# A change to a kernel

A Trainium2 kernel in raw Bass. Each change is traced through the code before it is run; then its result is given, and at the end why.

## The inputs

From the reference program:

~~~python
D_MODEL = 2048
BATCH = 1
SEQ = 256
DEPTH = 1
D_MIX = D_MODEL
D_RNN = D_MIX // 2
RNN_BLOCKS = 16
RNN_BLOCK = D_RNN // RNN_BLOCKS
CONV_WIDTH = 4
LRU_C = 8.0
MLA_HEADS = 8
QK_NOPE = 128
QK_ROPE = 64
V_HEAD = 128
D_ATT = MLA_HEADS * V_HEAD
Q_LORA = 512
KV_LORA = 512
ROPE_THETA = 10000.0
Q_BLOCK = 128
EPS = 1e-6
IN_SPLITS = (D_RNN, D_RNN, Q_LORA, KV_LORA, QK_ROPE, D_ATT)
D_IN = D_RNN + D_RNN + Q_LORA + KV_LORA + QK_ROPE + D_ATT
ADA_SCALE = 0.5
DEPTH_2 = 2
CHUNK = 64
N_A_LAYERS = DEPTH_2 // 2
N_B_LAYERS = DEPTH_2 - N_A_LAYERS
HEAD_DIM = 128
A_HEADS = D_MODEL // (2 * HEAD_DIM)
A_QK_WIDTH = A_HEADS * 2 * HEAD_DIM
A_V_WIDTH = A_HEADS * 2 * HEAD_DIM
B_HEADS = D_MODEL // HEAD_DIM
B_WIDTH = B_HEADS * HEAD_DIM
ROT_DIM = HEAD_DIM // 4
ROPE_THETA_2 = 500000.0
D_FF = 256 * ((8 * D_MODEL // 3 + 255) // 256)
CONV_WIDTH_2 = 3
_drawn_inputs = setup_inputs
def setup_inputs(seed=0):
    out = dict(first_inputs(seed))
    for name, value in second_inputs(seed + 1).items():
        if name != "x":
            out[name + "_2"] = value
    return out
def setup_inputs(seed=0):
    import zlib
    import numpy as np
    out = dict(_drawn_inputs(seed))
    spreads = {}
    factors = {'conv_b': 4.911,
     'b_rg_a': 25.26,
     'b_rg_x': 8.0,
     'q_a_norm': 8.0,
     'kv_a_norm': 8.0,
     'q_norm_nope': 8.0,
     'q_norm_rope': 8.0,
     'k_norm_nope': 8.0,
     'k_norm_rope': 8.0,
     'ffn_norm_g_2': 3.305,
     'a_q_norm_g_2': 3.837,
     'a_k_norm_g_2': 4.109,
     'a_lambda_k2_2': 44.482,
     'a_subln_g_2': 3.412,
     'kv_norm_g_2': 16.426,
     'ffn_conv_b_2': 8.0}
    for name, (base, spread) in spreads.items():
        noise = np.random.default_rng([zlib.crc32(name.encode()), seed]).standard_normal(out[name].shape)
        drawn = base * np.exp(spread * noise) if base else spread * noise
        out[name] = __import__('jax').numpy.asarray(drawn.astype(out[name].dtype))
    for name, factor in factors.items():
        out[name] = (out[name] * factor).astype(out[name].dtype)
    return out
~~~

## The kernel

This version passes the check below. Parts that the changes do not touch are left out, as marked.

~~~python
from contextlib import ExitStack, contextmanager
import numpy as np
import concourse.bass as bass
from concourse import mybir
F32 = mybir.dt.float32
F32R = mybir.dt.float32r
BF16 = mybir.dt.bfloat16
I32 = mybir.dt.int32
ALU = mybir.AluOpType
ACT = mybir.ActivationFunctionType
AX_X = mybir.AxisListType.X
LN_EXP = "natural_log_exp_and_others"
P = 128
TOK = 256
# ... lines 15 to 42 left out
UK = 4
RING = 4
ADA_PARTS = [(0, 2), (2, 2), (4, 2), (6, 2), (8, 4), (12, 2), (14, 2)]
# ... lines 46 to 60 left out
ONE_RING, ONE_SPACE = 8, RING * UK * 512
ONE_SPAN, _at = [], 0
for _n in range(ONE_UNITS):
    _lora = _n < XR_AT and not any(q <= _n < q + 8 for q in QUARTER_AT)
    _size = LORA_COLS if _lora else UK * 256
    if _n == ONE_UNITS - 8:
        _at = ONE_SPACE // 2
    if _at + _size > ONE_SPACE:
# ... lines 69 to 84 left out
VEC = {}
# ... lines 86 to 118 left out
        self.sem, self.n, self.turn, self.per = sem, 0, None, 0
# ... lines 120 to 137 left out
class Tallies:
    def __init__(self, sems):
# ... lines 140 to 149 left out
        self.raw_in, self.unit_split = slots[:RING], slots[RING:]
# ... lines 151 to 161 left out
    def turns(self, eng, count, **per):
        names = SEMAPHORES + [f"{name}{s}" for name in ("raw_in", "unit_split") for s in range(RING)]
        with eng.Fori(0, count) as i:
            start = [t.n for t in self.all]
            for t, name in zip(self.all, names):
                t.turn, t.per = i, per.get(name, 0)
            yield i
            moved = {name: t.n - n for name, t, n in zip(names, self.all, start) if t.n != n}
            assert moved == {k: v for k, v in per.items() if v}, f"a turn moves {moved}"
            for t, n in zip(self.all, start):
                t.n, t.turn = n + t.per * count, None
def splits(units):
    return {f"unit_split{s}": units // RING for s in range(RING)}
FIRST_SEMAPHORES = (
    ["zeroed", "ada_used", "mod_ready", "mod_read", "xm_ready", "half_out", "half_added", "lora_read", "w1_used",
     "one_turned_ready", "one_turned_read", "one_sums_ready", "one_sums_read", "one_sq_ready", "one_rs_ready",
     "one_scores_ready", "one_scores_read", "one_mixed_ready", "one_mixed_read", "one_heads_out", "rgw_zeroed", "pack_in",
     "ada_product"]
    + [f"ada_in{s}" for s in range(ADA_RING)] + [f"w1_in{s}" for s in range(ONE_RING)]
    + [f"bank_read{b}" for b in range(4)] + [f"gate_in{s}" for s in range(RING)])
class FirstBlock:
    def __init__(self, sems):
        (self.zeroed, self.ada_used, self.mod_ready, self.mod_read, self.xm_ready, self.half_out, self.half_added, self.lora_read, self.w1_used,
         self.turned_ready, self.turned_read, self.sums_ready, self.sums_read, self.sq_ready, self.rs_ready,
         self.scores_ready, self.scores_read, self.mixed_ready, self.mixed_read, self.heads_out, self.rgw_zeroed,
         self.pack_in, self.ada_product, *slots) = [Tally(s) for s in sems]
        self.ada_in, slots = slots[:ADA_RING], slots[ADA_RING:]
        self.w1_in, slots = slots[:ONE_RING], slots[ONE_RING:]
        self.bank_read, self.gate_in = slots[:4], slots[4:]
def ada_on_tensor(n):
    return n % KT >= ADA_SHARED.get(n // KT, KT)
def ada_taken(n):
    mine = ada_on_tensor(n)
    return sum(1 for m in range(n + 1) if ada_on_tensor(m) == mine)
N_VECTORS = len(VEC_ROWS) - 1 + 2 + 3 + 1
FIRST_PACK = 6
# ... lines 198 to 204 stand in the diff
        at = VEC[name]
        if name in ("q_norm_rope", "k_norm_rope"):
            for e in range(2):
                yield at // P, (at % P, 1, e * ROPE), t[name]
            continue
        src = t[name]
        if name == "conv_w":
            src = src.rearrange("l j (f p) -> (l j f) p", p=P)
        elif len(src.shape) == 1:
            src = src.rearrange("(f p) -> f p", p=P)
        else:
            src = src.rearrange("l (f p) -> (l f) p", p=P)
        yield at // P, (at % P, rows, 0), src
    for first, src in ((VEC_CONV_W, t["ffn_conv_w_2"].rearrange("l j (f p) -> (l j f) p", p=P)),
                       (VEC_CONV_B, t["ffn_conv_b_2"].rearrange("l (f p) -> (l f) p", p=P))):
        done, rows = 0, src.shape[0]
        while done < rows:
            n = min(rows - done, P - (first + done) % P)
            yield (first + done) // P, ((first + done) % P, n, 0), src[done:done + n, :]
            done += n
def program(nc, t, out, consts):
    ctx = ExitStack()
    with ctx:
        sems = [ctx.enter_context(nc.semaphore(n)) for n in SEMAPHORES]
        sems += [ctx.enter_context(nc.semaphore(f"{name}{s}")) for name in ("raw_in", "unit_split") for s in range(RING)]
        first_sems = [ctx.enter_context(nc.semaphore(n)) for n in FIRST_SEMAPHORES]
        def flat(tile):
            return tile.rearrange("p a b -> p (a b)")
        def sb(name, shape, dt=F32):
            return ctx.enter_context(nc.sbuf_tensor(name, [P, *shape], dt))
        def begin_at(name, step):
            skip = (step - nc.sbuf_base) % 256
            if skip:
                sb(name, [skip // 4])
# ... lines 239 to 246 stand in the diff
        epsc, tiny = sb("epsc", [1]), sb("tiny", [1])
        identb = sb("identb", [P], BF16)
        causalb = sb("causalb", [P], BF16)
        chunkb = sb("chunkb", [P], BF16)
        vcol = sb("vcol", [PACKS * P])
        mod = sb("mod", [48])
        cosA, sinA = sb("cosA", [TOK]), sb("sinA", [TOK])
        sp8 = sb("sp8", [3, 8])
        small = sb("small", [48])
        S = [sb(f"S{e}", [2, TOK]) for e in range(2)]
        positions = S[0].bitcast(I32)
        LR = nc.alloc_sbuf_tensor_at("LR", [P, 2, 2, 3 * P], F32R, offset=nc.sbuf_base - 4 * TOK * 4)
        sq = [sb(f"sq{e}", [2, TOK]) for e in range(2)]
        rs = sb("rs", [2, TOK])
# ... lines 261 to 270 stand in the diff
        half = nc.alloc_sbuf_tensor_at("half", [P, KT, TOK], F32, offset=xs_at + KT * TOK * 4)
        gate_sum = nc.alloc_sbuf_tensor_at("gate_sum", [P, GATE_COLS], F32, offset=xs_at + KT * TOK * 4)
        ys = nc.alloc_sbuf_tensor_at("ys", [P, GROUP, 2 * TOK], F32R, offset=base)
        class Overlay:
            def __init__(self, prefix, start):
                self.prefix, self.at = prefix, start
            def __call__(self, name, shape, dt=F32):
# ... lines 278 to 286 stand in the diff
        xc = nc.alloc_sbuf_tensor_at("xc", [P, 4, 2, TOK], F32, offset=base + 8 * TOK * 4)
        ri = nc.alloc_sbuf_tensor_at("ri", [P, 4, 2, 2 * TOK], F32, offset=base + 16 * TOK * 4)
        o = Overlay("pro_", tail)
        xrow = o("xrow", [2, D])
        ada = o("ada", [2 * D])
        packs = o("packs", [PACKS, P])
        o = Overlay("one_", tail)
        rgw = o("rgw", [2, 8, P])
        p1 = [o(f"p{e}", [3 * P]) for e in range(2)]
        pT1 = [o(f"pT{e}", [3 * P]) for e in range(2)]
        qn, kn = o("qn", [8, TOK]), o("kn", [8, TOK])
        v1 = o("v", [2, HEADS * V_DIM])
        qpe = o("qpe", [4, TOK])
        ssq = sb("ssq", [2, TOK])
        rx, rxT = sb("rx", [TOK]), sb("rxT", [2])
        kpe = sb("kpe", [TOK])
        cos1, sin1 = sb("cos1", [TOK]), sb("sin1", [TOK])
        xrp = sb("xrp", [2, 3 + TOK])
        ones_r = sb("ones_r", [P], F32R)
        tri_r = sb("tri_r", [P], F32R)
        o = Overlay("two_", tail)
        qA, kA, vA = o("q", [2, TOK]), o("k", [2, TOK]), o("v", [2, TOK])
        pA, wA, wTA = o("p", [2, 3 * P]), o("w", [3 * P]), o("wT", [3 * P])
        oA = o("o", [2, TOK])
        qturn, kturn = o("qturn", [2, TOK]), o("kturn", [2, TOK])
        o = Overlay("three_", tail)
        LB = [o(f"L{e}", [3 * P]) for e in range(2)]
# ... lines 314 to 320 stand in the diff
        ob = [o(f"ob{e}", [2, TOK]) for e in range(2)]
        acc = [ctx.enter_context(nc.psum_tensor(f"acc{b}", [P, 2, 512], F32)) for b in range(2)]
        sums = ctx.enter_context(nc.psum_tensor("sums", [P, 512], F32))
# ... lines 324 to 329 stand in the diff
        def bank(b):
            return acc[b // 2][:, b % 2, :]
        def unit_tiles(n):
            return w1[:, ONE_SPAN[n][0]:ONE_SPAN[n][0] + UK * 256].rearrange("p (k n) -> p k n", k=UK)
        def lora_rows(n):
            return w1[:, ONE_SPAN[n][0]:ONE_SPAN[n][0] + LORA_COLS]
        def col(name, k=0):
            at = VEC[name] + k
            return vcol[:, at:at + 1]
        def both(tile):
            return tile[:, :].unsqueeze(1).to_broadcast([P, 2, TOK])
        def two(bank):
            return bank[:, :].rearrange("p (a b) -> p a b", a=2)
        block = ctx.enter_context(nc.Block())
        @block.sync
        def _(sp):
            T = Tallies(sems)
            F = FirstBlock(first_sems)
            unit = [FIRST_SLOT]
            def load(*pieces):
                s = unit[0] % RING
                if unit[0] < RING + FIRST_SLOT:
                    sp.wait_ge(T.gate_used.sem, GATE_LOADS - RING + s + 1)
                else:
                    sp.wait_ge(*T.unit_split[s].next())
                unit[0] += 1
                for to, src in pieces:
                    sp.dma_start(to(raw[:, s, :]), src).then_inc(T.raw_in[s].sem, UNIT // len(pieces))
            def tiles(w, row, cols, rows=UK):
                return w[row:row + rows * P, cols].rearrange("(k p) n -> p k n", p=P)
            def whole(slot):
                return slot.rearrange("p (k n) -> p k n", k=UK)
            def pair(w, cols, blocks=KT, row=0):
                for k in range(0, blocks, UK):
                    n = min(UK, blocks - k)
                    load((lambda slot, n=n: slot[:, 0:n * 256].rearrange("p (k n) -> p k n", k=n),
                          tiles(w, row + k * P, cols, n)))
# ... lines 367 to 371 left out
            def ada_load(part, r):
                n = ada_loads[0]
                ada_loads[0] += 1
                k0, kn = ADA_PARTS[part]
# ... lines 376 to 378 left out
                sp.dma_start(aring[:, n % ADA_RING, 0:2 * kn * P].rearrange("p (s c) -> p s c", s=2),
                             w_ada[r * P:(r + 1) * P, 0:2 * D].rearrange("p (s c) -> p s c", s=2)[:, :, k0 * P:(k0 + kn) * P])\
# ... lines 381 to 392 left out
            def pair_load(col0, u):
                one_load((unit_tiles, tiles(w_in, u * UK * P, slice(col0, col0 + 256))))
            def quarter_load(i, u):
                pair_load((XR + 256 * i) if i < 4 else (GR + 256 * (i - 4)), u)
            def gate_load():
                n = gate_loads[0]
                gate_loads[0] += 1
                if n >= RING:
                    sp.wait_ge(T.gate_used.sem, n - RING + 1)
                r, c = n % KT, 2 * D + (n // KT) * GATE_COLS
                sp.dma_start(raw[:, n % RING, :], w_ada[r * P:(r + 1) * P, c:c + GATE_COLS])\
                  .then_inc(F.gate_in[n % RING].sem, 16)
# ... lines 405 to 439 left out
            for m, name in enumerate(("w_rg_a", "w_rg_x")):
                for b in range(2):
                    r = slice(64 * b, 64 * b + 64)
# ... lines 443 to 463 left out
            def output_product(w, row=0, blocks=KT):
                per = 2 * -(-blocks // UK)
                with T.turns(sp, 4, **splits(per)) as i:
                    for e in range(2):
                        pair(w, bass.ds(i * 512 + e * 256, 256), blocks, row)
            def woven_product(w):
                for rows in (range(0, KT - UK, UK), range(KT - UK, KT, UK)):
                    for e in range(2):
                        for k in rows:
                            load((whole, tiles(w, k * P, slice(e * 256, e * 256 + 256))))
# ... lines 474 to 477 left out
            for n in range(8):
                cols = slice(n * 256, (n + 1) * 256)
                pair(w_out, cols)
# ... lines 481 to 492 left out
                for e in range(2):
                    for part in range(3):
                        pair(qkv, bass.ds(i * 512 + (part * D + e * 256), 256))
            woven_product(t["a_w_o_2"][0])
            ffn(0)
            for w, at in ((t["b_w_kv_2"], 0), (t["b_w_kv_2"], D), (t["b_w_q_2"][0], 0)):
                with T.turns(sp, B_HEADS // 4, **splits(8)) as i:
                    for e in range(2):
                        pair(w, bass.ds(i * 512 + (at + e * 256), 256))
            woven_product(t["b_w_o_2"][0])
            ffn(1)
        @block.gpsimd
        def _(pool):
            F = FirstBlock(first_sems)
            for k0, kn in ADA_PARTS:
                pool.memset(ada[:, 2 * P * k0:2 * P * (k0 + kn)], 0.0).then_inc(F.zeroed.sem, 1)
            pool.wait_ge(F.turned_ready.sem, 1 + KT // 4 + 1)
            pool.memset(rgw[:, :, :, :], 0.0).then_inc(F.rgw_zeroed.sem, 1)
        @block.tensor
        def _(pe):
            T = Tallies(sems)
            F = FirstBlock(first_sems)
            units, pairs = [FIRST_SLOT], [0]
            def next_acc():
                a = acc[pairs[0] % 2]
                if pairs[0] >= 2:
                    pe.wait_ge(*T.acc_read.next())
                else:
                    take(2 * pairs[0], 2 * pairs[0] + 1)
                pairs[0] += 1
                return a
            def unit_product(a, right, k0, blocks, before=None, tokens_out=False):
                s = units[0] % RING
                units[0] += 1
                pe.wait_ge(*T.unit_split[s].next())
# ... lines 528 to 543 stand in the diff
            def pair(right, blocks=KT, before=None, after=None, acc_wait=True, tokens_out=False):
                a = next_acc()
                for n, k0 in enumerate(range(0, blocks, UK)):
                    unit_product(a, right, k0, blocks, before, tokens_out)
                    if after:
                        after(n)
            def feature_sums(src, weights, out, first=True, last=True):
                for e in range(2):
                    mm = pe.matmul(out, weights, src[:, e, :], start=first and e == 0, stop=last and e == 1)
                return mm
            pe.wait_ge(*T.const_in.next(16))
            pe.wait_ge(T.c_in.sem, 16)
            pe.transpose(turned[:, 0:KT], packs[0:KT, 0, :], cst[0:KT, 0:KT]).then_inc(F.turned_ready.sem, 1)
            pe.wait_ge(F.zeroed.sem, len(ADA_PARTS))
            for b in range(4):
                pe.matmul(bank(b), ident, ada[:, 2 * D - 512:2 * D], start=True, stop=False)
            pe.wait_ge(*T.x_in.next(16))
            pe.wait_ge(T.dve_step.sem, 1)
            for g in range(KT // 2 + 1):
                if g < KT // 2:
                    out, ready, read = ((turned, F.turned_ready, F.turned_read), (scores, F.scores_ready, F.scores_read))[g % 2]
                    if g != 1:
                        pe.wait_ge(*read.next())
                    for e in range(2):
                        for m in range(2):
                            at = 256 * e + P * m
                            mm = pe.transpose(out[:, at:at + P], xrow[:, m, (2 * g + e) * P:(2 * g + e + 1) * P], ident)
                    mm.then_inc(ready.sem, 1)
                if g:
                    pe.wait_ge(*F.sq_ready.next())
                    feature_sums(sq[(g - 1) % 2], ones[:, :], sums[:, 0:TOK], g == 1, g == KT // 2)\
                        .then_inc(F.sums_ready.sem, 1)
            def turn_packs(first, last):
                pe.wait_ge(*F.turned_read.next())
                for n, k in enumerate(range(first, last)):
# ... lines 579 to 590 left out
            def mod_columns(part):
                pe.wait_ge(F.ada_used.sem, ada_taken(KT * part + ADA_SHARED.get(part, KT) - 1))
                pe.wait_ge(F.mod_read.sem, part)
                k0, kn = ADA_PARTS[part]
# ... lines 595 to 597 left out
                for n in range(2 * kn):
                    c, at = KT * (n // kn) + k0 + n % kn, (2 * k0 + n) * P
                    if part in ADA_SHARED:
                        mm = pe.matmul((scores, sums)[part][:, n * P:n * P + WIDE], ada[:, at:at + P], ones[:, 0:WIDE],
                                       start=False, stop=n == 2 * kn - 1)
                    else:
                        mm = pe.matmul(mixed[:, c:c + 1], ada[:, at:at + P], ones[:, 0:1], start=True, stop=True)
# ... lines 605 to 626 left out
            def two_tiles(out, right, k0, tokens_out=False, after=None):
                w = unit_tiles(one_unit())
                for j in range(2):
                    for k in range(UK):
                        x = right[:, k0 + k, :]
# ... lines 632 to 711 left out
            def latent_scores(hd):
                pe.wait_ge(*F.scores_read.next())
                r = ROPE * (hd % 2)
                for m in range(2):
                    q, w = slice(m * P, m * P + P), P * (m + 1)
                    at = m * P
                    pe.matmul(scores[:, at:at + w], qn[:, hd, q], kn[:, hd, 0:w], start=True, stop=False)
                    pe.matmul(scores[:, at:at + w], qpe[r:r + ROPE, hd // 2, q], kpe[r:r + ROPE, 0:w], start=False, stop=False)
                    mm = pe.matmul(scores[:, at + w - P:at + w], identb[:, :], causalb[:, :], start=False, stop=True)
# ... lines 721 to 727 left out
            def weigh(e, value, wT):
                at = e * TOK
                pe.matmul(mixed[:, at:at + TOK], value(0), wT[:, 0:TOK], start=True, stop=False)
                return pe.matmul(mixed[:, at + P:at + TOK], value(1), wT[:, TOK:TOK + P], start=False, stop=True)
# ... lines 732 to 774 left out
            def attention(slot):
                at = slot - 2
                if at % 2 == 0 and 0 <= at < 16:
                    latent_scores(at // 2)
                if at % 2 == 0 and 2 <= at < 18:
                    latent_turn(at // 2 - 1)
                if at >= 5 and (at - 5) % 4 == 0:
                    latent_out((at - 5) // 4)
# ... lines 783 to 838 left out
            def woven_product(meanwhile):
                T.lo_out.n += KT // 2
                ready, right = T.lo_out.n, lambda k: ys[:, k, :]
# ... lines 842 to 846 left out
                for k0 in range(0, KT - UK, UK):
                    unit_product(one, right, k0, KT)
                    meanwhile(0, k0 + UK)
                other = next_acc()
                for k0 in range(0, KT - UK, UK):
                    unit_product(other, right, k0, KT, before=lambda k: meanwhile(1, k))
                unit_product(one, right, KT - UK, KT, before=gated)
                unit_product(other, right, KT - UK, KT)
                with T.turns(pe, 3, acc_read=2, **splits(2 * KT // UK)):
                    for e in range(2):
                        pair(right)
            def residual_product(blocks=KT, stored=False, tiles=2, gates=None, meanwhile=None):
                T.lo_out.n += blocks // tiles
                ready = T.lo_out.n
                out = gates or {0: 2 // tiles, blocks - 2: 0}
                def gated(k):
                    if meanwhile and k >= blocks - 3:
# ... lines 864 to 866 left out
                def turn_out(e):
                    pe.wait_ge(*T.res_ready.next())
                    pe.wait_ge(*T.turned_read.next())
                    for j in range(2):
                        for m in range(2):
                            at = m * TOK + j * P
                            mm = pe.transpose(turned[:, at:at + P], fin[e][:, j, m * P:m * P + P], ident)
                    mm.then_inc(T.turned_ready.sem, 1)
                def two_pairs(first):
                    for e in range(2):
# ... lines 877 to 881 left out
                        pair(lambda k: ys[:, k, :], blocks, before=gated if first and e == 0 else None, after=after)
                per = dict(acc_read=2, **splits(2 * -(-blocks // UK)))
# ... lines 884 to 894 left out
            def diff_scores(c):
# ... lines 896 to 898 left out
                for m in range(2):
                    at, w = m * P, P * (m + 1)
                    pe.matmul(scores[:, at:at + w], qA[:, c, m * P:m * P + P], kA[:, c, 0:w], start=True, stop=False)
                    mm = pe.matmul(scores[:, at + w - P:at + w], identb[:, :], chunkb[:, :], start=False, stop=True)
# ... lines 903 to 955 left out
            def ffn(last):
# ... lines 957 to 961 left out
                for g in range(2):
# ... lines 963 to 968 left out
                    residual_product(GROUP, stored=g == 1 and last, tiles=1)
# ... lines 970 to 1011 left out
                        if n == 0 and not first:
                            stick_out()
                        if n == 0 and not (first and e == 0):
                            stick_scores()
                        if n == 3 and not (first and e == 0):
                            stick_sums(1)
                    def at_tile(k):
                        if k == 3 * UK + 1:
                            stick_sums(0)
                    pair(lambda k: xs[:, k, :], before=normed if first and e == 0 else at_tile, after=after)
            two_query_pairs(True)
            with T.turns(pe, B_HEADS // 4 - 1, **splits(8), acc_read=2, scores_read=2, turned_read=2,
                         weights_ready=4, mixed_read=6, probs_out=4):
                two_query_pairs(False)
            def last_heads(e, k):
                if (e, k) in ((0, UK), (1, 8)):
                    stick_out()
                if (e, k) == (0, UK):
                    stick_scores()
                if (e, k) in ((0, 3 * UK), (1, 4)):
                    stick_sums(e)
            woven_product(last_heads)
            ffn(True)
        @block.scalar
        def _(act):
            T = Tallies(sems)
            F = FirstBlock(first_sems)
            hi_count = [FIRST_SLOT]
            f = nc.scalar.activation
            def hi(n=1):
                for _ in range(n):
                    s = hi_count[0] % RING
                    act.wait_ge(*T.raw_in[s].next(UNIT))
                    if hi_count[0] >= RING + FIRST_SLOT:
                        act.wait_ge(*T.unit_used.next())
# ... lines 1047 to 1053 stand in the diff
                f(to[0], to[1], ACT.Copy).then_inc(T.hi_out.sem, 1)
            def root(width, n, to=None):
                act.wait_ge(*T.sums_ready.next())
                r = flat(rs[:, :, :])[:, 0:width] if to is None else to
                f(r, sums[:, 0:width], ACT.Ln, scale=1.0 / n, bias=epsc[:, 0:1]).then_inc(*T.sums_read.one())
                act.wait_ge(T.sums_read.sem, T.sums_read.now())
                f(r, r, ACT.Exp, scale=-0.5).then_inc(T.rs_ready.sem, 1)
            norms = [0]
            def norm_splits(n):
                for _ in range(n):
                    g = norms[0] % (KT // 2)
                    norms[0] += 1
                    split((xs[:, 2 * g:2 * g + 2, 0:TOK], tmp[g % 2][:, :, :]))
            act.preload_act_table(ACT.Silu)
            act.wait_ge(*F.turned_ready.next())
            f(small[:, 8:24], turned[:, 0:KT], ACT.Silu).then_inc(*F.turned_read.one())
            def vector_load(pack, part, src, landed):
                act.dma_start(packs[part[0]:part[0] + part[1], pack, part[2]:part[2] + src.shape[1]], src)\
                   .then_inc(landed.sem, 16)
            vectors = list(vector_loads(t))
            for v in vectors[:FIRST_PACK]:
                vector_load(*v, F.pack_in)
            act.preload_act_table_set(LN_EXP)
            for g in range(KT // 2):
                here, ready, read = ((turned, F.turned_ready, F.turned_read), (scores, F.scores_ready, F.scores_read))[g % 2]
                act.wait_ge(*ready.next())
                if g >= 2:
                    act.wait_ge(*F.sums_ready.next())
                f(flat(sq[g % 2][:, :, :]), here[:, :], ACT.Square).then_inc(F.sq_ready.sem, 1)
                f(flat(h[:, 2 * g:2 * g + 2, :]), here[:, :], ACT.Copy).then_inc(*read.one())
            def root_of(bank_sums, n, to, read, ready):
                f(to, bank_sums, ACT.Ln, scale=1.0 / n, bias=epsc[:, 0:1]).then_inc(*read.one())
                act.wait_ge(read.sem, read.now())
                f(to, to, ACT.Exp, scale=-0.5).then_inc(ready.sem, 1)
            act.wait_ge(*F.sums_ready.next(2))
            root_of(sums[:, 0:TOK], D, rs[:, 0, :], F.sums_read, F.rs_ready)
            def columns(first, last):
                act.wait_ge(*F.turned_ready.next())
                for n, k in enumerate(range(first, last)):
                    r = PACK_ROWS[k]
                    w = f(vcol[:, k * P:k * P + r], turned[:, n * P:n * P + r], ACT.Copy)
# ... lines 1095 to 1104 left out
            for i in range(8):
                act.wait_ge(F.w1_used.sem, QUARTER_AT[0] + i + 1)
                f(flat(half[:, 2 * i:2 * i + 2, :]), (turned, sums)[i % 2][:, :], ACT.Copy).then_inc(F.half_out.sem, 1)
# ... lines 1108 to 1140 left out
            for n, (what, g) in enumerate(U_PAIRS):
# ... lines 1142 to 1150 left out
                else:
                    f(v1[:, :, 256 * g:256 * g + 256], bank(U_BANK[n]).rearrange("p (m c) -> p m c", m=2), ACT.Copy)\
# ... lines 1153 to 1178 left out
            def latent_turned(hd):
                act.wait_ge(*F.turned_ready.next())
                f(pT1[hd % 2][:, :], turned[:, 0:3 * P], ACT.Copy).then_inc(*F.turned_read.one())
            def att_split(it):
                act.wait_ge(F.mixed_read.sem, 4 + it)
                f(ys[:, 8 + 2 * it:10 + 2 * it, 0:TOK], tmp[0][:, :, :], ACT.Copy).then_inc(T.hi_out.sem, 1)
# ... lines 1185 to 1225 left out
            def turned_to(to, width=3 * P):
                act.wait_ge(*T.turned_ready.next())
                f(to, turned[:, 0:width], ACT.Copy).then_inc(*T.turned_read.one())
            def residual_product(units=8, squares=True, stored=False, ahead=0, table=True, woven=False):
                def store(e, at, before):
# ... lines 1231 to 1233 left out
                    act.dma_start(out[0].rearrange("(m p) n -> p m n", p=P)[:, :, at], ob[e][:, :, :])\
                       .then_inc((T.store0, T.store1)[e].sem, 16)
                def two_pairs(first, i=None):
                    for e in range(2):
                        hi(2 if first and woven else units // 2 - (ahead if first and e == 0 else 0))
                        if squares:
                            act.wait_ge(*T.res_ready.next())
                            tiles = slice(2 * e, 2 * e + 2) if first else bass.ds(i * 4 + (4 + 2 * e), 2)
                            f(sq[e][:, :, :], h[:, tiles, :], ACT.Square).then_inc(T.sq_ready.sem, 1)
                            split((xs[:, tiles, 0:TOK], tmp[e][:, :, :]))
                        if stored and first and e == 1:
                            store(0, slice(0, TOK), 16)
# ... lines 1246 to 1251 left out
                per = {f"raw_in{s}": units // RING * UNIT for s in range(RING)}
# ... lines 1253 to 1261 left out
                if stored:
                    store(1, slice(7 * TOK, 8 * TOK), 4 * 16)
# ... lines 1264 to 1280 left out
            def two_heads(first, i=None):
                for e in range(2):
# ... lines 1283 to 1316 left out
                    if live:
                        diff_out_split(slice(0, 2) if first else bass.ds(i * 4 + (2 + 2 * e), 2))
# ... lines 1319 to 1332 left out
            diff_out_split(slice(14, 16))
            residual_product(table=False, woven=True)
            def ffn(last):
# ... lines 1336 to 1344 left out
                for g in range(2):
                    if g == 0:
                        for e in range(2):
                            pair_of_tiles(slice(e, e + 1), e, rooted=e == 0)
# ... lines 1349 to 1355 left out
                    last_one = g == 1 and last
                    residual_product(12, squares=g == 1 and not last, stored=last_one, ahead=RING if last_one else 0)
# ... lines 1358 to 1369 left out
            def stick_high(e):
                act.wait_ge(*T.breaks_ready.next())
                f(LR[:, e, 0, :], LB[e][:, :], ACT.Copy).then_inc(T.breaks_high.sem, 1)
# ... lines 1373 to 1402 left out
                    hi(1)
                    if live:
                        stick_weights(0)
                        stick_weights(1)
            two_query_pairs(True)
            with T.turns(act, B_HEADS // 4 - 1, unit_used=8, scores_ready=2, turned_ready=2, act_step=8, for_dve=4, breaks_ready=4,
                         for_act=4, split_me=2, raw_in0=2 * UNIT, raw_in1=2 * UNIT, raw_in2=2 * UNIT,
                         raw_in3=2 * UNIT) as i:
                two_query_pairs(False, i)
            hi(1)
            stick_breaks(1)
            stick_high(1)
            stick_split(slice(12, 14))
            hi(1)
            stick_weights(0)
            stick_weights(1)
            hi(1)
            stick_split(slice(14, 16))
            T.turned_read.n += B_HEADS // 2
            residual_product(table=False, woven=True)
            ffn(True)
        @block.vector
        def _(dve):
            T = Tallies(sems)
            F = FirstBlock(first_sems)
            pairs = [0]
            tt, ts, stt = dve.tensor_tensor, dve.tensor_scalar, dve.scalar_tensor_tensor
            def step(op):
                op.then_inc(*T.dve_step.one())
            def own(tally=T.dve_step):
                dve.wait_ge(tally.sem, tally.now())
            unit = [FIRST_SLOT]
            def split_units(count=1):
                for _ in range(count):
# ... lines 1437 to 1444 stand in the diff
                pairs[0] += 1
                dve.wait_ge(*T.unit_used.next(units))
                dve.tensor_reduce(out_tiles, a[:, 0:tiles, :].rearrange("p t (b c) -> p t c b", b=2), axis=AX_X, op=ALU.add)\
                    .then_inc(*(T.dve_step if by else T.acc_read).one())
                own(T.dve_step if by else T.acc_read)
                if by == "rows":
                    tt(out_tiles, out_tiles, both(rx), ALU.mult).then_inc(*T.acc_read.one())
                if by == "partitions":
                    for m in range(2):
                        w = ts(out_tiles[:, m, :], out_tiles[:, m, :], rxT[:, m:m + 1], None, ALU.mult)
                    w.then_inc(*T.acc_read.one())
                if by:
                    own(T.acc_read)
            def roots_in():
                dve.wait_ge(*T.rs_ready.next())
            def tokens_roots():
                dve.wait_ge(*T.mixed_ready.next())
                dve.tensor_copy(rxT[:, :], mixed[:, 0:2]).then_inc(*T.mixed_read.one())
                own(T.mixed_read)
            def lo(to, src):
                dve.wait_ge(*T.hi_out.next())
                tt(to[:, :, TOK:2 * TOK], src, to[:, :, 0:TOK], ALU.subtract).then_inc(*T.lo_out.one())
            def norm(value, splits=()):
                for g in range(KT // 2 + 1):
                    if g < KT // 2:
                        if g >= 2:
                            own(T.lo_out)
                        for e in range(2):
                            w = value(2 * g + e, tmp[g % 2][:, e, :])
                        w.then_inc(*T.split_me.one())
                    if g:
                        if g == KT // 2:
                            own(T.split_me)
                        lo(xs[:, 2 * g - 2:2 * g, :], tmp[(g - 1) % 2][:, :, :])
# ... lines 1479 to 1492 left out
            def ada_rows(part, r0, r1):
                k0, kn = ADA_PARTS[part]
                here = ada[:, 2 * P * k0:2 * P * (k0 + kn)]
# ... lines 1496 to 1502 left out
            def modulated(part):
                k0, kn = ADA_PARTS[part]
                b_ada = vcol[:, VEC["b_ada"]:VEC["b_ada"] + 2 * KT]
                here = [tile.rearrange("p (s k) -> p s k", s=2)[:, :, k0:k0 + kn]
# ... lines 1507 to 1512 left out
                tt(*here, ALU.add).then_inc(*F.mod_read.one())
                own(F.mod_read)
                scales = mod[:, KT + k0:KT + k0 + kn]
                step(ts(scales, scales, 1.0, None, ALU.add))
                own()
                for k in range(k0, k0 + kn):
# ... lines 1519 to 1522 left out
            def normed_tiles(g):
                two_tiles = slice(2 * g, 2 * g + 2)
                step(tt(xm[:, two_tiles, :], h[:, two_tiles, :], rs[:, 0, :].unsqueeze(1).to_broadcast([P, 2, TOK]), ALU.mult))
# ... lines 1526 to 1536 left out
            def quarter_out(q, i):
                dve.wait_ge(F.w1_used.sem, QUARTER_AT[q] + i + 1)
                here = half[:, 2 * i:2 * i + 2, :]
                tt(here, two((turned, sums)[i % 2]), here, ALU.add).then_inc(F.half_added.sem, 1)
# ... lines 1541 to 1544 left out
            tt(small[:, 0:1], col("a_lambda_q1_2"), col("a_lambda_k1_2"), ALU.mult)
            tt(small[:, 1:2], col("a_lambda_q2_2"), col("a_lambda_k2_2"), ALU.mult).then_inc(*T.cols_ready.one())
# ... lines 1547 to 1561 left out
            step(ts(turns_of[:, :, :], turns_of[:, :, :], ROUND, ROUND, ALU.add, ALU.subtract))
# ... lines 1563 to 1591 left out
            step(tt(s_, e_, p_, ALU.mult))
            ada_rows(3, 2, 3)
            own()
            step(tt(s2, s_, s_, ALU.mult))
# ... lines 1596 to 1616 left out
            step(tt(small[:, 4:5], small[:, 3:4], small[:, 2:3], ALU.subtract))
# ... lines 1618 to 1635 left out
            def rotate(x, m, turned_x, cos, sin, ready, read):
                dve.wait_ge(*ready.next())
                tt(m, turned_x, sin, ALU.mult).then_inc(*read.one())
                step(tt(x, x, cos, ALU.mult))
                own()
                return tt(x, x, m, ALU.add)
# ... lines 1642 to 1654 left out
            def rnn_in(it):
# ... lines 1656 to 1662 left out
                tt(xrp[:, :, 3:3 + TOK], out.rearrange("p (a b) -> p a b", a=2), half[:, 2 * it:2 * it + 2, :], ALU.add)\
# ... lines 1664 to 1689 left out
            def gate_row():
# ... lines 1691 to 1695 left out
                dve.wait_ge(F.gate_in[n % RING].sem, 16 * (n // RING + 1))
                c = small[:, 8 + r:9 + r]
                if r == 0:
                    w = ts(gate_sum[:, :], raw[:, n % RING, :], c, None, ALU.mult)
                else:
                    own(T.gate_used)
                    w = stt(gate_sum[:, :], raw[:, n % RING, :], c, gate_sum[:, :], ALU.mult, ALU.add)
# ... lines 1703 to 1745 left out
            def rnn_squares(it):
# ... lines 1747 to 1749 left out
                step(tt(a2[:, :, :], a, a, ALU.mult))
# ... lines 1751 to 1754 left out
                step(tt(ix, ix, xc[:, it, :, :], ALU.mult))
            def rnn_scan(it):
# ... lines 1757 to 1759 left out
                step(tt(ix, ix, one_minus[it][:, :, :], ALU.mult))
# ... lines 1761 to 1765 left out
            def att_out(g):
                dve.wait_ge(F.bank_read[GA_BANK[g]].sem, GA_READ[g])
                dve.wait_ge(*F.mixed_ready.next())
                tt(tmp[0][:, :, :], two(mixed), S[0][:, :, :], ALU.mult).then_inc(*F.mixed_read.one())
            def att_lo(it):
                lo(ys[:, 8 + 2 * it:10 + 2 * it, :], tmp[0][:, :, :])
            def rnn_gate(i):
                dve.wait_ge(F.w1_used.sem, GR_AT + i + 1)
                here = half[:, 8 + 2 * i:10 + 2 * i, :]
                tt(here, two(bank(GR_BANK[i])), here, ALU.add).then_inc(F.bank_read[GR_BANK[i]].sem, 1)
            def rnn_out(i):
                dve.wait_ge(*T.for_dve.next())
                own()
                tt(S[1][:, :, :], xc[:, i, :, :], half[:, 8 + 2 * i:10 + 2 * i, :], ALU.mult).then_inc(*T.split_me.one())
# ... lines 1780 to 1811 left out
            tt(mod[:, 2 * KT:3 * KT], sums[:, 0:KT], vcol[:, VEC["b_ada"] + 2 * KT:VEC["b_ada"] + 3 * KT], ALU.add)\
# ... lines 1813 to 1816 left out
            def residual_product(blocks=KT, gain=None, stored=False, gated=False, first_splits=4, woven=False):
                units = -(-blocks // UK)
                def two_pairs(first, i=None, final=False):
                    for e in range(2):
# ... lines 1821 to 1825 left out
                        at = 2 * e if first else i * 4 + (4 + 2 * e)
                        def ds(start, n):
                            return slice(start + at, start + at + n) if first or final else bass.ds(start + at, n)
# ... lines 1829 to 1833 left out
                        else:
                            w = tt(fin[e][:, :, :] if stored else h[:, tiles, :], h[:, tiles, :], S[e][:, :, :], ALU.add)
                        w.then_inc(*T.res_ready.one())
                        if gain is not None:
# ... lines 1838 to 1844 left out
                            else:
                                w = tt(ssq[:, :, :], ssq[:, :, :], sq[e][:, :, :], ALU.add)
# ... lines 1847 to 1861 left out
            def head_turn(x, turned_x):
                here, m = x[0:ROT, :, :], tmp[1][0:ROT, :, :]
                dve.wait_ge(*T.turn_in.next(32))
                tt(m, turned_x[0:ROT, :, :], both(sinA)[0:ROT, :, :], ALU.mult)
                step(tt(here, here, both(cosA)[0:ROT, :, :], ALU.mult))
                own()
                tt(here, here, m, ALU.add).then_inc(*T.heads_out.one())
            def diff_weights():
# ... lines 1870 to 1873 left out
                for m in range(2):
                    part = slice(m * P, m * P + (m + 1) * P)
# ... lines 1876 to 1878 left out
                for m in range(2):
                    part = slice(m * P, m * P + (m + 1) * P)
                    w = stt(wA[:, part], pA[:, 1, part], small[:, 38 + m:39 + m], wA[:, part], ALU.mult, ALU.add)
                w.then_inc(*T.weights_ready.one())
            def diff_out(turn=None, last=False):
# ... lines 1884 to 1890 left out
                tt(sq[0][:, 0, :], sq[0][:, 0, :], sq[0][:, 1, :], ALU.add).then_inc(*T.out_squares.one())
                if turn:
                    turn()
                if turn or last:
# ... lines 1895 to 1902 left out
            def two_heads(first, i=None):
                for e in range(2):
# ... lines 1905 to 1934 left out
                    if live:
                        diff_out_lo(slice(0, 2) if first else bass.ds(i * 4 + (2 + 2 * e), 2))
# ... lines 1937 to 1947 left out
            diff_out(last=True)
            diff_out_lo(slice(14, 16))
            residual_product(gain=VEC["ffn_norm_g_2"], woven=True)
            def ffn(layer):
# ... lines 1952 to 1955 left out
                def pair_of_tiles(g, ds, e):
# ... lines 1957 to 1967 left out
                    tt(tmp[e][:, 0, :], UG[e][:, 0, 2:2 + TOK], cv[e][:, :], ALU.mult).then_inc(*T.split_me.one())
# ... lines 1969 to 1971 left out
                for g in range(2):
# ... lines 1973 to 1977 left out
                    if skip:
                        for e in range(2):
                            pair_of_tiles(g, lambda start, e=e: slice(start + e, start + e + 1), e)
# ... lines 1981 to 2008 left out
            def stick_breaks(e, bank_read):
# ... lines 2010 to 2016 left out
                tt(ends(a), ends(z), twice(C_CAP), ALU.min)
                dve.tensor_copy(a[:, P:TOK], z[:, P:TOK]).then_inc(*bank_read.one())
                own()
                tt(ends(l), ends(l), twice(C_STRICT), ALU.mult).then_inc(T.breaks_ready.sem, 1)
            def stick_low(e):
                dve.wait_ge(*T.breaks_high.next())
                tt(LR[:, e, 1, :], LB[e][:, :], LR[:, e, 0, :], ALU.subtract).then_inc(*T.weights_ready.one())
            def stick_logs(e):
                dve.wait_ge(*T.mixed_ready.next())
                tt(AB[e][:, :], AB[e][:, :], mixed[:, 0:3 * P], ALU.subtract).then_inc(*T.mixed_read.one())
# ... lines 2027 to 2035 left out
            def two_query_pairs(first, i=None):
                for e in range(2):
                    live = not (first and e == 0)
                    heads = slice(2 * e, 2 * e + 2) if first else bass.ds(i * 4 + (4 + 2 * e), 2)
# ... lines 2040 to 2077 left out
            stick_lo(slice(12, 14))
# ... lines 2079 to 2082 left out
            stick_lo(slice(14, 16))
            residual_product(gain=VEC["ffn_norm_g_2"] + KT, woven=True)
            ffn(1)
            assert T.hi_ready.n == UNITS
# ... lines 2087 to 2101 left out
~~~

## The check

Each version is built for the chip and then run in the instruction-level simulator with its race detector on. The run must end, and the outputs must be finite and agree with the reference within bounds. A version can fail by a data race, a semaphore race, a deadlock, NaN or inf, wrong values, a read of memory that it has not written, or a refusal by the build. The simulator fills memory that was never written with NaN and refuses most reads of bytes that still belong to an earlier tile.

## Change 1, to the kernel above

~~~diff
--- before.py
+++ after.py
@@ -198,7 +198,8 @@
 RES_STAGES = 6
 UNIT = 64
 FIRST_SLOT = 2
-WEIGHTS_STEP, MOVING_STEP = 160, 64
+WEIGHTS_STEP, TILES_STEP, MOVING_SHIFT = 128, 64, 0
+HALF_GAP = 20
 UNITS = 32 + 96 + 32 + 2 * (2 * 88 + 2 * 48) + 96 + 32
 def vector_loads(t):
     for name, rows in VEC_ROWS[1:]:
@@ -239,8 +240,8 @@
         h = sb("h", [KT, TOK])
         begin_at("weights_gap", WEIGHTS_STEP)
         wr_at = nc.sbuf_base
-        wr = sb("wr", [RING, UK, 512], F32R)
-        w1 = nc.alloc_sbuf_tensor_at("w1", [P, ONE_SPACE], F32, offset=wr_at)
+        wr = sb("wr", [2, RING * UK * 256 + HALF_GAP], F32R)
+        w1 = nc.alloc_sbuf_tensor_at("w1", [P, ONE_SPACE], F32, offset=-(-wr_at // 32) * 32)
         raw = sb("raw", [RING, UK * 256])
         cst = sb("cst", [C_COLS * P + 2])
         ones = sb("ones", [P])
@@ -261,10 +262,11 @@
         tmp = [sb(f"tmp{e}", [2, TOK]) for e in range(2)]
         YS = GROUP * 2 * TOK * 4
         ARENA = 32 * 1024
-        begin_at("slab_gap", MOVING_STEP)
-        slab = ctx.enter_context(nc.sbuf_tensor("slab", [P, YS + ARENA], mybir.dt.uint8))
-        base = nc.sbuf_base - (YS + ARENA)
-        begin_at("stream_gap", MOVING_STEP)
+        begin_at("slab_gap", TILES_STEP)
+        SLAB = YS + 2 * MOVING_SHIFT + ARENA
+        slab = ctx.enter_context(nc.sbuf_tensor("slab", [P, SLAB], mybir.dt.uint8))
+        base = nc.sbuf_base - SLAB
+        begin_at("stream_gap", TILES_STEP)
         xs = sb("xs", [KT, 2 * TOK], F32R)
         xs_at = nc.sbuf_base - KT * 2 * TOK * 4
         xm = nc.alloc_sbuf_tensor_at("xm", [P, KT, TOK], F32, offset=xs_at)
@@ -278,9 +280,9 @@
                 n = 4 if dt != BF16 else 2
                 where = self.at
                 self.at += -(-n * int(np.prod(shape)) // 32) * 32
-                assert self.at <= base + YS + ARENA, (self.prefix, name, self.at - base)
+                assert self.at <= base + SLAB, (self.prefix, name, self.at - base)
                 return nc.alloc_sbuf_tensor_at(self.prefix + name, [P, *shape], dt, offset=where)
-        tail = base + 16 * 2 * TOK * 4
+        tail = base + 16 * 2 * TOK * 4 + 2 * MOVING_SHIFT
         aring = nc.alloc_sbuf_tensor_at("aring", [P, ADA_RING, 1024], F32, offset=base)
         qx = nc.alloc_sbuf_tensor_at("qx", [P, LT, TOK], F32, offset=base)
         kvx = nc.alloc_sbuf_tensor_at("kvx", [P, LT, TOK], F32, offset=base + LT * TOK * 4)
@@ -314,7 +316,7 @@
         AB = [o(f"A{e}", [3 * P]) for e in range(2)]
         qB, kcur, vcur = o("q", [2, TOK]), o("kcur", [2, TOK]), o("vcur", [2, TOK])
         kB, vB = o("k", [B_HEADS, TOK]), o("v", [2, B_HEADS * HD])
-        o = Overlay("ffn_", base + YS)
+        o = Overlay("ffn_", base + YS + 2 * MOVING_SHIFT)
         UG = [o(f"ug{e}", [2, 2 + TOK]) for e in range(2)]
         cv = [o(f"cv{e}", [TOK]) for e in range(2)]
         fin = [o(f"fin{e}", [2, TOK]) for e in range(2)]
@@ -324,6 +326,8 @@
         scores = ctx.enter_context(nc.psum_tensor("scores", [P, 512], F32))
         turned = ctx.enter_context(nc.psum_tensor("turned", [P, 512], F32))
         mixed = ctx.enter_context(nc.psum_tensor("mixed", [P, 512], F32))
+        def half_of(part, s):
+            return wr[:, part, s * UK * 256:(s + 1) * UK * 256]
         def const(n, rows=P, cols=P):
             return cst[0:rows, n * P:n * P + cols]
         ident = const(C_IDENT)
@@ -528,16 +532,17 @@
                 for k in range(k0, min(k0 + UK, blocks)):
                     if before:
                         before(k)
-                    w, x, first, last = wr[:, s, k - k0, :], right(k), k == 0, k == blocks - 1
+                    tile = slice((s * UK + k - k0) * 256, (s * UK + k - k0 + 1) * 256)
+                    both_halves, high, low = wr[:, :, tile], wr[:, 0, tile], wr[:, 1, tile]
+                    x, first, last = right(k), k == 0, k == blocks - 1
                     for j in range(2):
                         cols = slice(j * P, j * P + P)
-                        low = slice(256 + j * P, 256 + j * P + P)
                         if tokens_out:
-                            wide = (a[:, j, :], x[:, cols], w)
-                            short = (a[:, j, 0:256], x[:, low], w[:, 0:256])
+                            wide = (a[:, j, :], x[:, cols], both_halves)
+                            short = (a[:, j, 0:256], x[:, 256 + j * P:256 + j * P + P], high)
                         else:
-                            wide = (a[:, j, :], w[:, cols], x)
-                            short = (a[:, j, 0:256], w[:, low], x[:, 0:TOK])
+                            wide = (a[:, j, :], high[:, cols], x)
+                            short = (a[:, j, 0:256], low[:, cols], x[:, 0:TOK])
                         for ops in ((short, wide) if last else (wide, short)):
                             mm = pe.matmul(*ops, start=first and ops is wide, stop=last and ops is wide)
                 mm.then_inc(T.unit_used.sem, 1)
@@ -1047,7 +1052,7 @@
                     else:
                         act.wait_ge(F.w1_used.sem, ONE_UNITS if s < FIRST_SLOT else ONE_UNITS - 4)
                     hi_count[0] += 1
-                    f(wr[:, s, :, 0:256], raw[:, s, :].rearrange("p (k n) -> p k n", k=UK), ACT.Copy)\
+                    f(half_of(0, s), raw[:, s, :], ACT.Copy)\
                         .then_inc(T.hi_ready.sem, 1)
             def split(to):
                 act.wait_ge(*T.split_me.next())
@@ -1437,8 +1442,7 @@
                     s = unit[0] % RING
                     unit[0] += 1
                     dve.wait_ge(*T.hi_ready.next())
-                    tt(wr[:, s, :, 256:512], raw[:, s, :].rearrange("p (k n) -> p k n", k=UK), wr[:, s, :, 0:256],
-                       ALU.subtract).then_inc(T.unit_split[s].sem, 1)
+                    tt(half_of(1, s), raw[:, s, :], half_of(0, s), ALU.subtract).then_inc(T.unit_split[s].sem, 1)
             def evac(out_tiles, tiles=2, units=4, by=None, split=0):
                 split_units(split)
                 a = acc[pairs[0] % 2]
~~~

### Trace

1. The diff, hunk by hunk.
 - Constants: `WEIGHTS_STEP` 160 to 128, `MOVING_STEP` becomes `TILES_STEP` at 64, `MOVING_SHIFT = 0` and `HALF_GAP = 20` are new.
 - `wr` goes from `[RING, UK, 512]` to `[2, RING * UK * 256 + HALF_GAP]`. `w1` still overlays it, at `wr_at` rounded up to 32.
 - The slab size becomes `SLAB`; the gap names use `TILES_STEP`.
 - Overlay bound, `tail` and the ffn overlay start gain `2 * MOVING_SHIFT`.
 - `half_of(part, s)` is new.
 - `unit_product` (PE) reads `high`, `low` and `both_halves` from the new layout, into `a[:, j, :]`.
 - `hi` (ACT) writes `half_of(0, s)`.
 - `split_units` (DVE) writes `half_of(1, s)` from `raw` and `half_of(0, s)`.
 No wait or increment is altered.

2. Constants and sizes. `begin_at` makes the base congruent to 128 modulo 256, so rounding to 32 leaves `w1` at `wr_at`. `wr` was 4·4·512·4 = 32768 bytes and is now 2·4116·4 = 32928. `w1` needs 8192·4 = 32768 bytes, so it lies inside `wr`. The growth is 160 bytes plus changed gaps. `weights_gap` moves by -32 or +224, so the tensors behind move by 128 or 384 bytes, and `slab` stays congruent to 64, so it moves by at most 512. `C_COLS` and `PACKS` are left out, so the total cannot be formed; the growth is small.

3. Slab, overlays, ffn start. With `MOVING_SHIFT = 0`, `SLAB` equals `YS + ARENA`, and `tail`, the assertion bound and the ffn start keep their old values relative to `base`. This closes on `MOVING_SHIFT` being 0.

4. PE operands. For s = 0, k - k0 = 0 the tile is 0..255; for s = 1, k - k0 = 2 it is 1536..1791; for s = 3, k - k0 = 3 it is 3840..4095, below 4116. The writer fills `s * 1024` to `(s + 1) * 1024` of each half, and tile (s, k) is the k-th 256 of that range, matching the contiguous `raw[:, s, :]`. In the plain form, `high[:, cols]` meets x of 512 columns and `low[:, cols]` meets `x[:, 0:TOK]`: the same products as before.

5. Is `both_halves` legal as a moving operand? It is [P, 2, 256] with a step of 4116 elements between halves, 512 columns in all, against an output of 512 columns, one 2 KiB bank. Partitions come from dim 0 only, and the step stays in the tensor's row (4116 + 4095 = 8211 < 8232). The column order is high, then low, as in the old `w`. Whether the builder accepts a two-dimensional output beside a moving operand with two free dims of equal count is not shown by any printed line; the element counts agree.

6. ACT and DVE operands. `half_of(0, s)` is [P, 1024], `raw[:, s, :]` is [P, 1024]; the types are as before. DVE writes the low half after `hi_ready`, PE reads after `unit_split`, and a reused slot waits `unit_used`. In the steady state the ring is still guarded per slot.

7. The first turns share bytes with `w1`. Does the old guard still cover the bytes each slot now occupies? The line is `act.wait_ge(F.w1_used.sem, ONE_UNITS if s < FIRST_SLOT else ONE_UNITS - 4)`, with N written for `ONE_UNITS`. `unit[0]` and `hi_count` start at `FIRST_SLOT` = 2, so the first slots are 2, 3, 0, 1. Slots 2 and 3 wait only for N - 4; slots 0 and 1 wait for N.

8. Where the last w1 units lie. `if _n == ONE_UNITS - 8: _at = ONE_SPACE // 2` puts unit N-8 at element 4096. Each full unit takes `UK * 256` = 1024 elements. N-8 takes 4096..5119, N-7 5120..6143, N-6 6144..7167, N-5 7168..8191. At N-4, `_at + _size > ONE_SPACE` holds (8192 + 1024). The body of that branch is left out, but the space wraps: N-4 at 0..1023, N-3 at 1024..2047, N-2 at 2048..3071, N-1 at 3072..4095. The two wait values fit exactly this placement.

9. Old layout. Slot s held 2048 elements from s·2048: slot 2 at 4096..6143, slot 3 at 6144..8191, exactly units N-8 to N-5. A count of N - 4 means those four are read. Slots 0 and 1 covered 0..4095, units N-4 to N-1, and waited for N. The guard was exact.

10. New layout. High half of slot 2: elements 2048..3071, the span of unit N-2. High half of slot 3: 3072..4095, the span of unit N-1. Low half of slot 2: 4116 + 2048 = 6164..7187, units N-6 and N-5; low half of slot 3: 7188..8211, unit N-5 and the tail behind `w1`. The low halves are covered by N - 4. The high halves are not: at `w1_used` = N - 4, PE has not finished units N-4 to N-1, yet ACT may write over N-2 and N-1.

11. Could something else order that write after the reads? `raw_in` for these slots follows `sp.wait_ge(T.gate_used.sem, GATE_LOADS - RING + s + 1)`, which concerns gate rows in `raw`, not `w1`. The engines run independently and only semaphores order them, as the Trainium skill says in its architecture overview. The place of the first `hi` calls among ACT's work is left out, so an earlier ACT wait that implies count N cannot be ruled out. The distinct N - 4 threshold does point to slots 2 and 3 being split ahead of the last four units. No printed line supplies the missing order: the only printed wait about these bytes is two units short for slot 2 (needs N - 1) and one whole count more short for slot 3 (needs N).

12. Slots 0 and 1. Their high halves, 0..2047, cover N-4 and N-3, and their low halves, 4116..6163, cover N-8 to N-6; both wait for N. These close.

13. Weighing. The new operands, spans and sizes hold, with the multi-dimensional moving operand a small build risk. The fault is the unchanged wait in `hi`: ACT's first copies into slots 2 and 3 overlay w1 units N-2 and N-1 while guarded only for N - 4. By the N - 4 count alone, both the PE reads and the incoming DMA writes of those units are unordered with it. The detector should report it before wrong values are compared. The forecast is a data race, unless an unprinted wait on ACT happens to order the copies.

Verdict before the run: it fails with a data race (chance of passing: 9 in 100).

### Result

The version failed with a data race.

~~~text
RaceCondition: Single-core race (core 0)
WRITE(wr) without proper synchronization with prior op READ(w1_49) which is PE instruction #898, but this WRITE is only synchronized with PE instructions through #897.
Prior Instruction I-3093 :  PE Matmult wait:S[w1_in5]>=640 out=[dt.float32@acc1_set:[[1024, 128], [1, 256]]] in=[dt.float32@xm_51_set+3072:[[4096, 128], [1, 256]], dt.float32@w1_49_set+3072:[[8192, 128], [1, 128]]] start_tensor_calc=False stop_tensor_calc=False tile_size=(128, 128) tile_position=(0, 0) 
Current Instruction I-8980 : ACT Activation wait:S[w1_used]>=74 out=[dt.float32r@wr_set+3072:[[8232, 128], [1, 1024]]] in=[dt.float32@raw_set+3072:[[4096, 128], [1, 1024]], 0, 1, 0] func=ActivationFunctionType.Copy  update:S[hi_ready]++1
~~~

## Trying a fix

Steps 8 to 11 already found this fault. `wr_set+3072` is slot 3's high half and `w1_49_set+3072` is unit N-1's place. The `w1_used>=74` wait is `ONE_UNITS - 4`. The fix makes slot 3 wait for `ONE_UNITS`, and slot 2, over unit N-2, for `ONE_UNITS - 1`.

~~~diff
--- before.py
+++ after.py
@@ -1051,5 +1051,5 @@
                         act.wait_ge(*T.unit_used.next())
                     else:
-                        act.wait_ge(F.w1_used.sem, ONE_UNITS if s < FIRST_SLOT else ONE_UNITS - 4)
+                        act.wait_ge(F.w1_used.sem, ONE_UNITS - 1 if s == FIRST_SLOT else ONE_UNITS)
                     hi_count[0] += 1
                     f(half_of(0, s), raw[:, s, :], ACT.Copy)\
~~~

Both halves of every first-turn slot then follow the last read of each unit under them; DVE's low half inherits the order through `hi_ready`. The new risk is a deadlock, if PE needs later ACT work to finish the last units. The message speaks against it: PE had already begun reading unit N-1 before the slot 3 write, and slot 2's write drew no report. A hidden fault in the new operands remains possible. Chance of passing: 83 in 100.

The patched version passed the check.

The patched version passed, without running on a chip. It confirms that the two thresholds cover the overlap and that no deadlock follows. It does not show whether the raised count for slot 2 was needed. The patch cures the fault and keeps the new layout; it gives up the early release at `ONE_UNITS - 4`. Before the run, the absence of a deadlock rested on ACT and PE lines that are left out above.

## Why change 1 failed

The deciding rule is that one engine's write into bytes that another engine reads must be ordered after that read by semaphores, directly or through a chain; it comes from the message and from the architecture overview of the Trainium skill. Before the change, `[RING, UK, 512]` kept slots 2 and 3 in the upper half, elements 4096 to 8191, which the early release suited. The new layout puts the high half of slot 3 at elements 3072 to 4095, over unit N-1, and the release count stayed at N - 4. A chip would be exposed too: ACT could overwrite weights before PE reads them.

The trace in hindsight. Steps 8 to 10 decided it, placing slot 3's high half on the last `w1` unit under the N - 4 wait.

Step 11 is false in "two units short for slot 2 (needs N - 1)": from N - 4 to N - 1 is three, and slot 3, needing N, is four short.

Steps 8 and 11 rested on the left-out wrap branch and ACT order. The result settles slot 3: no unseen wait covers I-3093. It names no slot 2 pair. ACT is ordered through #897, just before the read, so an unprinted order may already cover unit N-2; the count of 74 alone does not. Step 13's claim about unordered DMA writes is likewise unconfirmed.

To carry over. When a buffer that overlays another is relaid, recompute for each slot which old tiles its new bytes cover, and compare every per-slot release count that was tuned to the old placement with the last read of those tiles.
